# A change to a kernel

A Trainium2 kernel in Tile for eight cores. Each change is traced through the code before it is run; then its result is given, and at the end why.

## The inputs

From the reference program:

~~~python
D_MODEL = 1024
BATCH = 1
SEQ = 512
DEPTH = 2
MIX_WIDTH = D_MODEL
A_HEADS = 6
A_QK_DIM = 32
A_V_DIM = 2 * A_QK_DIM
A_WIDTH = A_HEADS * A_V_DIM
POOL_WINDOWS = (2, 4, 8, 16)
POOL_GROUP_DIM = 64
POOL_GROUPS = len(POOL_WINDOWS)
POOL_WIDTH = POOL_GROUPS * POOL_GROUP_DIM
C_HEADS = 6
C_KV_GROUPS = 2
C_HEADS_PER_GROUP = C_HEADS // C_KV_GROUPS
C_HEAD_DIM = 64
C_WIDTH = C_HEADS * C_HEAD_DIM
C_KV_WIDTH = C_KV_GROUPS * C_HEAD_DIM
CMP_BLOCK = 32
CMP_STRIDE = 16
SEL_BLOCK = 64
N_SEL = 16
WINDOW = 512
N_BRANCH = 3
FORCED_SCORE = 1.0e4
D_FF = 4 * D_MODEL
ROPE_THETA = 10000.0
LN_EPS = 1e-5
RMS_EPS = 1e-6
ALPHA = (2 * DEPTH) ** 0.25
BETA = (8 * DEPTH) ** -0.25
Q_BLOCK = 128
NSA_Q_BLOCK = 64
N_IN = sum(IN_SPLITS)
kernel_name = "hymba_diffattn_pool_nsa_deepnorm"
_drawn_inputs = setup_float32
def setup_float32(seed: int = 0) -> dict:
    key = jax.random.key(0)
    ks = jax.random.split(key, 22)
    def nrm(k, shape, s):
        return jax.random.normal(k, shape, jnp.float32) * s
    return {
        'x': nrm(ks[0], (BATCH, SEQ, D_MODEL), 1.0),
        'w_in': nrm(ks[1], (DEPTH, D_MODEL, N_IN), D_MODEL ** -0.5),
        'lam_q1': nrm(ks[2], (DEPTH, A_QK_DIM), 0.1),
        'lam_k1': nrm(ks[3], (DEPTH, A_QK_DIM), 0.1),
        'lam_q2': nrm(ks[4], (DEPTH, A_QK_DIM), 0.1),
        'lam_k2': nrm(ks[5], (DEPTH, A_QK_DIM), 0.1),
        'subln_g': 1.0 + nrm(ks[6], (DEPTH, A_V_DIM), 0.02),
        'w_pool': nrm(ks[7], (DEPTH, POOL_GROUPS, POOL_GROUP_DIM, POOL_GROUP_DIM), POOL_GROUP_DIM ** -0.5),
        'pool_scale': 1.0 + nrm(ks[8], (DEPTH, POOL_WIDTH), 0.1),
        'cmp_pe_k': nrm(ks[9], (DEPTH, CMP_BLOCK, C_HEAD_DIM), 0.1),
        'cmp_pe_v': nrm(ks[10], (DEPTH, CMP_BLOCK, C_HEAD_DIM), 0.1),
        'w_cmp_k': nrm(ks[11], (DEPTH, CMP_BLOCK, C_HEAD_DIM, C_HEAD_DIM), (CMP_BLOCK * C_HEAD_DIM) ** -0.5),
        'w_cmp_v': nrm(ks[12], (DEPTH, CMP_BLOCK, C_HEAD_DIM, C_HEAD_DIM), (CMP_BLOCK * C_HEAD_DIM) ** -0.5),
        'w_out': nrm(ks[13], (DEPTH, MIX_WIDTH, D_MODEL), BETA * MIX_WIDTH ** -0.5),
        'ln1_g': 1.0 + nrm(ks[14], (DEPTH, D_MODEL), 0.02),
        'ln1_b': nrm(ks[15], (DEPTH, D_MODEL), 0.02),
        'w_up': nrm(ks[16], (DEPTH, D_MODEL, D_FF), D_MODEL ** -0.5),
        'w_down': nrm(ks[17], (DEPTH, D_FF, D_MODEL), BETA * D_FF ** -0.5),
        'ln2_g': 1.0 + nrm(ks[18], (DEPTH, D_MODEL), 0.02),
        'ln2_b': nrm(ks[19], (DEPTH, D_MODEL), 0.02),
    }
def setup_float32(seed=0):
    import zlib
    import numpy as np
    out = dict(_drawn_inputs(seed))
    spreads = {}
    factors = {'lam_q1': 2.785,
     'lam_k1': 3.65,
     'lam_q2': 4.552,
     'subln_g': 8.0,
     'pool_scale': 2.735,
     'cmp_pe_k': 8.0,
     'cmp_pe_v': 3.469}
    for name, (base, spread) in spreads.items():
        noise = np.random.default_rng([zlib.crc32(name.encode()), seed]).standard_normal(out[name].shape)
        drawn = base * np.exp(spread * noise) if base else spread * noise
        out[name] = __import__('jax').numpy.asarray(drawn.astype(out[name].dtype))
    for name, factor in factors.items():
        out[name] = (out[name] * factor).astype(out[name].dtype)
    return out
def setup_inputs():
    return {k: jnp.asarray(v).astype(jnp.bfloat16) for k, v in setup_float32(0).items()}
~~~

## The kernel

This version passes the check below. Parts that the changes do not touch are left out, as marked.

~~~python
import math
import ml_dtypes
import numpy as np
from concourse import mybir
import concourse.bass as bass
BF = mybir.dt.bfloat16
F32 = mybir.dt.float32
AF = mybir.ActivationFunctionType
OP = mybir.AluOpType
AX = mybir.AxisListType
T = 512
D = 1024
DEPTH = 2
ALPHA = (2 * DEPTH) ** 0.25
LN_EPS = 1e-5
RMS_EPS = 1e-6
NEG = -1e30
BIG = 3.0e38
GROUPS = [list(range(8))]
def input_shard_spec():
    eight = ("core_a", "core_b", "hbm")
    return {
        "w_up": (None, None, eight),
        "w_down": (None, eight, None),
    }
class InOrder:
    def __init__(self, tc, eng):
        self._tc, self._eng = tc, eng
    def __getattr__(self, name):
        fn = getattr(self._eng, name)
        def call(*a, **k):
            ins = fn(*a, **k)
            self._tc.keep_in_program_order(ins)
            return ins
        return call
class Packer:
    def __init__(self):
        self.parts, self.off, self.w = [], {}, 0
    def add(self, name, arr):
        arr = np.asarray(arr, np.float32)
        arr = arr.reshape(arr.shape[0], arr.shape[1], -1) if arr.ndim > 2 else arr
        self.off[name] = (self.w, arr.shape[-1])
        self.parts.append(arr)
        self.w += arr.shape[-1]
    def array(self):
        return np.concatenate(self.parts, axis=-1)
def per_core_tables():
# ... lines 48 to 52 left out
    def tab(dim):
        inv = 1.0 / (10000.0 ** (np.arange(0, dim, 2, dtype=np.float64) / dim))
        ang = tq * inv[None, None, :]
        return np.cos(ang), np.sin(ang)
# ... lines 57 to 67 left out
        def tabh(dim):
            ang = th * (1.0 / (10000.0 ** (np.arange(0, dim, 2, dtype=np.float64) / dim)))[None, None, :]
            return np.cos(ang), np.sin(ang)
# ... lines 71 to 79 left out
    def mask(tqq, n):
        tk = (8 * np.arange(n)[None, :] + r).reshape(1, 1, 8 * n)
        return np.where(tk <= tqq, 0.0, NEG)
# ... lines 83 to 92 left out
    M = np.zeros((8, 128, 4, 4, 64), np.float32)
# ... lines 94 to 106 left out
def const_tables():
    pk = Packer()
    p = np.arange(128)
    pk.add("ident", np.eye(128, dtype=np.float32))
    pk.add("mA", (p[:, None] // 32 == np.arange(4)[None, :]).astype(np.float32))
    hh, qq = p // 64, p % 32
# ... lines 113 to 121 left out
def kernel(tc, ins, outs):
    nc = tc.nc
    out = outs[0]
    V, A, G, PE, SP = (InOrder(tc, e) for e in (nc.vector, nc.scalar, nc.gpsimd, nc.tensor, nc.sync))
# ... lines 126 to 132 left out
    with tc.sbuf_pool(name="sb", bufs=1) as sb, tc.sbuf_pool(name="wk", bufs=1) as wk, \
            tc.psum_pool(name="ps", bufs=1) as psp:
        cnt = [0]
        def S(shape, dt=BF, name=None):
            return sb.tile(shape, dt, name=name)
        BUFS = {"hs": 3, "ht": 3, "hu": 3, "KTh": 2, "gh": 2, "hr": 2, "xT": 2, "zb": 4, "xh": 2, "hid": 2, "part": 2, "lnt": 2, "lnst": 2, "lnjk": 2, "lnms": 2, "lnnv": 2, "lnrs": 2, "lny": 2,
                "sq": 2, "rst": 2, "Pt": 7, "PTC": 4, "PTA": 4, "Dg": 5, "rq": 4, "sm": 4, "rcp": 4}
        def W(shape, dt=BF, tag="w"):
            cnt[0] += 1
            return wk.tile(shape, dt, name=f"{tag}{cnt[0]}", tag=tag, bufs=BUFS.get(tag, 1))
        def P(nm, tag="S", dt=F32):
            cnt[0] += 1
            return psp.tile([128, 512 if dt == F32 else 1024], dt, name=f"P{nm}_{cnt[0]}", tag=f"b{tag}", bufs={"S": 3, "T": 3, "O": 2}[tag])
        ct = S([128, cb.shape[1]], name="ct")
        A.dma_start(out=ct[:], in_=cb_d[:, :])
        wdn = [S([128, 4, 1024], name="wdn")] * 2
        xs = wdn[0]
# ... lines 150 to 165 left out
        def side_loads():
            for l in range(DEPTH):
                A.dma_start(out=wg[:, l], in_=ins["w_in"][l].rearrange("(k p) c -> p k c", p=128)[:, :, 2560:2578])
            for k, nm in enumerate(("ln1_g", "ln1_b", "ln2_g", "ln2_b")):
                A.dma_start(out=lnv[:, k], in_=ins[nm][:, :].rearrange("l (n c) -> n l c", n=4))
        pct = S([128, pcb.shape[2]], name="pct")
        def C(name):
            o, w = co[name]
            return ct[:, o:o + w]
        def PC(name):
            o, w = pco[name]
            return pct[:, o:o + w]
        ident = C("ident")
        lamt = S([128, 4, 2, 32], name="lamt")
        prow = S([16, 64], name="prow")
        qrow = S([16, 128], name="qrow")
        wc = S([128, 2, 2, 4, 64], name="wc")
        invc = S([128, 2, 64], F32, name="invc")
# ... lines 184 to 186 left out
        lamc = S([128, 2], F32, name="lamc")
        G.memset(qrow[:], 0.0)
        def small_loads():
            SP.dma_start(out=pct[:], in_=pc_d[bass.ds(pid, 1)].rearrange("o p f -> (o p) f"))
            for kv, (pn, wn) in enumerate((("cmp_pe_k", "w_cmp_k"), ("cmp_pe_v", "w_cmp_v"))):
                wsrc = ins[wn][:, :, :, :].rearrange("l (a c) d e -> c d (l a) e", c=8)
                psrc = ins[pn][:, :, :].rearrange("l (a c) d -> c (l a) d", c=8)
                SP.dma_start(out=wc[0:64, kv].rearrange("p l a e -> p (l a) e"), in_=wsrc[bass.ds(pid, 1)].rearrange("o d a e -> (o d) a e"))
                SP.dma_start(out=prow[8 * kv:8 * kv + 8, :], in_=psrc[bass.ds(pid, 1)].rearrange("o a d -> (o a) d"))
        def param_loads():
            SP.dma_start(out=qrow[0:2, 0:64], in_=ins["subln_g"][:, :])
            SP.dma_start(out=qrow[2:6, :], in_=ins["pool_scale"][:, :].rearrange("l (a p) -> (l a) p", p=128))
            for k, nm in enumerate(("lam_q1", "lam_k1", "lam_q2", "lam_k2")):
                SP.dma_start(out=lamt[:, k].rearrange("p a b -> p (a b)"), in_=ins[nm][:, :].flatten().partition_broadcast(128))
        def more_loads():
            for l in range(DEPTH):
                for gp in range(2):
                    SP.dma_start(out=wpool[64 * gp:64 * gp + 64, l], in_=ins["w_pool"][l].rearrange("(a g) c d -> g c a d", g=2)[gp])
            SP.dma_start(out=pairM[:], in_=pair_d[:, :])
            SP.dma_start(out=invc[:].rearrange("p a b -> p (a b)"), in_=inv_d[bass.ds(pid, 1)].rearrange("o p f -> (o p) f"))
# ... lines 207 to 211 left out
        def gated(cell, o_ap, i_ap, gate):
            G.tensor_copy(cell, gate)
            SP.dma_start(out=o_ap, in_=i_ap)
        def load_wout(l, gate, *parts):
            w = ins["w_out"][l]
            for part in parts:
                if part < 2:
                    k0, k1 = ((0, 2), (2, 5))[part]
                    gated(wout[l][0:1, k0, 0:1], wout[l][:, k0:k1, :], w[128 * k0:128 * k1, :].rearrange("(k p) c -> p k c", p=128), gate)
                else:
                    for g in range(2):
                        r0 = 640 + 192 * g
                        gated(wout[l][64 * g:64 * g + 1, 5, 0:1], wout[l][64 * g:64 * g + 64, 5:8, :], w[r0:r0 + 192, :].rearrange("(j e) c -> e j c", e=64), gate)
        def load_ffn(l, gate, which=("up", "down")):
            for kk in range(2 if "up" in which else 0):
                gated(wup[l][0:1, 4 * kk, 0:1], wup[l][:, 4 * kk:4 * kk + 4], ins["w_up"][l].rearrange("(k p) c -> p k c", p=128)[:, 4 * kk:4 * kk + 4], gate)
            for kk in range(2 if "down" in which else 0):
                gated(wdn[l][0:1, 2 * kk, 0:1], wdn[l][:, 2 * kk:2 * kk + 2], ins["w_down"][l].rearrange("(k p) c -> p k c", p=128)[:, 2 * kk:2 * kk + 2], gate)
        def load_win1(gate, *pieces):
            src = ins["w_in"][1].rearrange("(k p) c -> p k c", p=128)
            for h, a, b in pieces:
                gated(w1[0:1, h, 0, a:a + 1], w1[:, h, :, a:b], src[:, :, 1280 * h + a:1280 * h + b], gate)
        VS = [S([128, 512], name=f"VS{l}") for l in range(DEPTH)]
        t1k = S([128, 384], name="t1k")
        t2k = S([128, 384], name="t2k")
        qC = S([128, 3, 2, 2, 32], name="qC")
        kcp = S([128, 2, 32], BF, name="kcp")
        epsl = S([128, 2], F32, name="epsl")
        V.memset(epsl[:, 0:1], LN_EPS)
# ... lines 241 to 245 left out
        PJ = S([128, 8, 160], name="PJ")
        KT = S([128, 8, 5, 64], name="KT")
        VL = S([128, 4, 512], name="VL")
        VH = S([128, 4, 384], name="VH")
        KC = S([128, 8, 64], BF, name="KC")
        XA = S([128, 8, 8, 64], name="XA")
        XF = [S([128, 8, 8, 32], name=f"XF{H}") for H in range(2)]
        RC = [S([128, 2, 1024], name=f"RC{H}") for H in range(2)]
        FIN = [t[:].rearrange("p r k i -> p r (k i)") for t in XF]
        shared = [t[:] for t in (PJ, KT, VL, VH, KC, *XF, *RC)]
        def transpose_x(zb, dst):
            pt = P("pt", "T", BF)
            for j in range(4):
                PE.transpose(pt[:, 128 * j:128 * j + 128], zb[:, 128 * j:128 * j + 128], ident)
            V.tensor_copy(dst[:].rearrange("p (n j) i -> p j n i", n=2), pt[:, 0:512].rearrange("p (j n i) -> p j n i", j=4, n=2))
        def keep_warm(n, src, tag="T"):
            wb = P("wb", tag)
            for _ in range(n):
                PE.matmul(wb[:], lhsT=src[:, 0:128], rhs=src, start=True, stop=True)
        def flat(t):
            return t[:].rearrange("p k i -> p (k i)")
        xT = W([128, 8, 64], tag="xT")
        small_loads()
        for j in range(4):
            keep_warm(1 - j // 2, ct[:, 0:512])
            for kh in range(2):
                pt = P("pt", "TTOTTOTO"[2 * j + kh], BF)
                for kk in range(4):
                    k = 4 * kh + kk
                    PE.transpose(pt[:, 128 * kk:128 * kk + 128], xs[:, j, 128 * k:128 * k + 128], ident)
                (V.tensor_copy if kh == 0 else A.copy)(XA[:, :, 4 * kh:4 * kh + 4, 16 * j:16 * j + 16].rearrange("p r k i -> p k r i"),
                                                       pt[:, 0:512].rearrange("p (k i r) -> p k r i", k=4, r=8))
# ... lines 278 to 281 left out
            def v4(ap, h):
                return ap.rearrange("p b (h e) -> p b h e", e=h)
# ... lines 284 to 289 left out
        class Norm:
            def __init__(self, acc, res, l, which):
                self.acc, self.res = acc, res
                self.g, self.b = lnp[:, l, 2 * which, :], lnp[:, l, 2 * which + 1, :]
            def s0(self):
                self.t = W([128, 256], F32, tag="lnt")
                self.st = W([128, 2], F32, tag="lnst")
                V.scalar_tensor_tensor(self.t[:], self.res, ALPHA, self.acc, OP.mult, OP.add, accum_out=self.st[:, 0:1])
                jk = W([128, 256], BF, tag="lnjk")
                A.activation(jk[:], self.t[:], AF.Square, accum_out=self.st[:, 1:2])
            def s1(self):
                self.pm = P("pm", "T")
                PE.matmul(self.pm[:, 0:2], lhsT=pairM[:], rhs=self.st[:], start=True, stop=True)
# ... lines 303 to 310 left out
            def s3(self):
                self.y = W([128, 256], BF, tag="lny")
                V.scalar_tensor_tensor(self.y[:], self.t[:], self.ms[:], self.g, OP.subtract, OP.mult)
            def s4(self):
                self.zb = W([128, 256], BF, tag="zb")
                V.scalar_tensor_tensor(self.zb[:], self.y[:], self.rs[:], self.b, OP.mult, OP.add)
                return self.zb[:]
            def s5(self, dst):
                pt = P("pt", "T", BF)
                for j in range(2):
                    PE.transpose(pt[:, 128 * j:128 * j + 128], self.zb[:, 128 * j:128 * j + 128], ident)
                V.tensor_copy(dst.rearrange("p (n j) i -> p j n i", n=4), pt[:, 0:256].rearrange("p (j n i) -> p j n i", j=2, n=4))
        with tc.collective(replica_groups=GROUPS, shared_outs=shared, sems=32) as cc:
            sem = iter(cc.sems)
            def send(*parts):
                s = next(sem)
                inc, dsts = 0, []
                for dst, src, pat in parts:
                    inc += cc.remote_dma_broadcast_einops(dst, src, remote_sem=s, **pat)
                    dsts.append(dst)
                cc.wait_inc(s, inc, acquire=dsts)
# ... lines 332 to 339 left out
            def gate_exp(pg):
                ge = W([128, 9], F32, tag="ge")
                V.tensor_scalar(ge[:], pg[:, 0:9], -1.0, 80.0, OP.mult, OP.min)
                A.activation(ge[:], ge[:], AF.Exp)
                return ge
            def gate_rec(ge):
                V.tensor_scalar(ge[:], ge[:], 1.0, None, OP.add)
                gates = W([128, 3, 3], F32, tag="gates")
                V.reciprocal(gates[:].rearrange("p j r -> p (j r)"), ge[:])
                V.tensor_tensor(gates[:, :, 0], gates[:, :, 0], PC("okr").to_broadcast([128, 3]), OP.mult)
                gb = W([128, 3, 3], tag="gateb")
                V.tensor_copy(gb[:].rearrange("p j r -> p (j r)"), gates[:].rearrange("p j r -> p (j r)"))
                return gates, gb
            def gate_c(gb):
                pgc = P("pgc", "T")
                for br in range(2):
                    for h in range(2):
                        PE.matmul(pgc[64 * br:64 * br + 64, 3 * h:3 * h + 3], lhsT=ident[:, 64 * h:64 * h + 64], rhs=gb[:, :, 1 + br], start=(h == 0), stop=(h == 1))
                gateC = W([128, 2, 3], F32, tag="gateC")
                V.tensor_copy(gateC[:].rearrange("p h j -> p (h j)"), pgc[:, 0:6])
                return gateC
            pjs = W([128, 8, 160], tag="pjs")
            pjb = [P("pj") for _ in range(3)]
            for n in range(2):
                for r in range(8):
                    b, o = r // 3, 160 * (r % 3)
                    for k in range(4 * n, 4 * n + 4):
                        for h in range(2):
                            PE.matmul(pjb[b][64 * h:64 * h + 64, o:o + 160], lhsT=XA[:, r, k, :], rhs=wT0[:, h, k, :],
                                      start=(r % 3 == 0 and k == 0), stop=(r in (2, 5, 7) and k == 7))
                    if n == 1 and r in (2, 5, 7):
                        dst = pjs[:, 3 * b:r + 1, :].rearrange("p r c -> p (r c)")
                        (A.copy if b != 1 else V.tensor_copy)(dst, pjb[b][:, 0:160 * (r % 3 + 1)])
            param_loads()
            send((PJ[:], pjs[:], dict(rearrange="R p S f -> S p R f")))
            for kv in range(2):
                G.tensor_copy(wc[64:128, kv].rearrange("p l a e -> p (l a e)"), wc[0:64, kv].rearrange("p l a e -> p (l a e)"))
            transpose_x(xb, xT)
            def norm_rows(k, tag):
                pl = P("pl", tag)
                PE.matmul(pl[:], lhsT=C("selN")[0:4, :], rhs=lnv[:, k].rearrange("n l c -> n (l c)"), start=True, stop=True)
                A.copy(lnp[:, :, k, :], pl[:].rearrange("p (l c) -> p l c", l=2))
            prx = P("prx", "O")
            for H in range(2):
                for m in range(4):
                    o = 64 * (m // 2) + 32 * H
                    PE.matmul(prx[32 * m:32 * m + 32, 256 * H:256 * H + 256], lhsT=ident[:, o:o + 32], rhs=xb[:, 256 * (m % 2):256 * (m % 2) + 256],
                              start=(H == 0), stop=(H == 1))
            A.copy(xr0[:].rearrange("p h c -> p (h c)"), prx[:])
            norm_rows(0, "O")
            ge = gate_exp(gate_matmul(0))
            for k in range(1, 4):
                norm_rows(k, "S")
            gcol = S([128, 2], F32, name="gcol")
            pscol = S([128, 2, 2], F32, name="pscol")
            lams = S([128, 2, 2], F32, name="lams")
            lame = S([128, 2, 2], F32, name="lame")
            def lambda_2():
                V.tensor_reduce(lams[:], lamp[:], AX.X, OP.add)
                A.activation(lame[:].rearrange("p a b -> p (a b)"), lams[:].rearrange("p a b -> p (a b)"), AF.Exp)
            def lambda_3():
                G.tensor_tensor(lamc[:], lame[:, 1, :], lame[:, 0, :], OP.subtract)
                for l in range(DEPTH):
                    li = 0.8 - 0.6 * math.exp(-0.3 * l)
                    G.tensor_scalar(lamc[:, l:l + 1], lamc[:, l:l + 1], -li, 1.0, OP.add, OP.mult)
                G.memset(lamc[0:32, :], 1.0)
                G.memset(lamc[64:96, :], 1.0)
            def lambda_4():
                for l in range(DEPTH):
                    li = 0.8 - 0.6 * math.exp(-0.3 * l)
                    for h in range(2):
                        V.tensor_scalar(gcol[64 * h:64 * h + 64, l:l + 1], ptq2[0:64, l:l + 1], 1.0 - li, None, OP.mult)
                V.tensor_copy(pscol[:].rearrange("p l a -> p (l a)"), ptq2[:, 2:6])
            ptq2 = P("ptq2", "T", BF)
            PE.transpose(ptq2[:, 0:16], qrow[:], ident[0:16, 0:16])
            class Head:
                def __init__(self):
                    self.w = {}
                def w_k(self, h, k):
                    if h == 0:
                        return ((0, w1[:, 0, k, 384:768]),)
                    w = w1[:, 1, k, 512:1280].rearrange("p (b t e) -> p b t e", t=2, e=128)
                    return ((0, w[:, 1:3, 0, :]), (256, w[:, 0, 0, :]))
                def w_q(self, h, k):
                    if h == 0:
                        return ((0, w1[:, 0, k, 0:384]),)
                    return ((0, w1[:, 1, k, 128:512].rearrange("p (g j e) -> p j g e", g=2, j=3)),)
                def proj(self, nm, H, ps=None):
                    ps = self.w[nm, H, "ps"] = P("p" + nm) if ps is None else ps
                    for kk in range(4):
                        ws = [(self.w_k if nm == "k" else self.w_q)(h, 4 * pa + kk) for pa in range(2) for h in range(2)]
                        for z in range(2):
                            for m, wl in enumerate(ws):
                                if z >= len(wl):
                                    continue
                                pa, h = m // 2, m % 2
                                o, rhs = wl[z]
                                n = 384 if len(wl) == 1 else (256, 128)[z]
                                r0 = 64 * h + 32 * pa
                                PE.matmul(ps[r0:r0 + 32, o:o + n], lhsT=xT[:, 4 * pa + kk, 32 * H:32 * H + 32], rhs=rhs,
                                          start=(kk == 0 and z == 0), stop=(kk == 3 and z == len(wl) - 1))
                def copy(self, nm, H):
                    t = self.w[nm, H] = W([128, 384], tag="hs")
                    A.copy(t[:], self.w[nm, H, "ps"][:, 0:384])
                    self.w[nm, H, 1], self.w[nm, H, 2] = W([128, 384], tag="ht"), W([128, 384], tag="hu")
                def rope(self, nm, H, h, e1=V):
                    r = slice(64 * h, 64 * h + 64)
                    rope_mul(self.w[nm, H][r, :].unsqueeze(1), 64 * h, (32, 64)[h], PC(f"cos{nm}{H}"), PC(f"sin{nm}{H}"),
                             self.w[nm, H, 1][r, :].unsqueeze(1), self.w[nm, H, 2][r, :].unsqueeze(1), e1, V)
                def fold(self, nm, H, bank, t, cols, o, first, last):
                    for i in (1, 2):
                        PE.matmul(bank[:, o:o + cols.stop - cols.start], lhsT=self.w[nm, H, i][:, 128 * t:128 * t + 128], rhs=C("eyeA")[:, cols],
                                  start=(first and i == 1), stop=(last and i == 2))
                def keys_t(self, H):
                    ptk = P("ptk", "T")
                    for t in range(3):
                        self.fold("k", H, ptk, t, slice(0, 64), 64 * t, t == 0, t == 2)
                    kts = W([128, 6, 32], tag="KTh")
                    A.copy(kts[:].rearrange("p a b -> p (a b)"), ptk[:, 0:192])
                    send((KT1[:, H], kts[:, 0:5, :], dict(repeat="R p a b -> S p R a b")))
                    if H == 0:
                        load_wout(1, kts[0:1, 0, 0:1], 2)
                    G.tensor_copy(self.kvT[:, 0, 32 * H:32 * H + 32], kts[:, 5, :])
                def queries_t(self, H):
                    ptq = [P("ptq", "T"), P("ptq", "T")]
                    for s_ in range(2):
                        for t in range(3):
                            self.fold("q", H, ptq[s_], t, slice(32 * s_, 32 * s_ + 32), 32 * t, t == 0, t == 2)
                    V.tensor_tensor(self.qA[:, :, H], ptq[0][:, 0:96].rearrange("p (t q) -> p t q", t=3).unsqueeze(2).to_broadcast([128, 3, 4, 32]),
                                    C("mA").unsqueeze(1).unsqueeze(3).to_broadcast([128, 3, 4, 32]), OP.mult)
                    for g in range(2):
                        r = slice(64 * g, 64 * g + 64)
                        A.copy(qC[r, :, H, g, :], ptq[1][r, 0:96].rearrange("p (t q) -> p t q", t=3))
                def values(self, ks, pv):
                    for k in ks:
                        w = w1[:, 1, k, 512:1280].rearrange("p (b t e) -> p b t e", t=2, e=128)
                        PE.matmul(pv[0:64, 0:512], lhsT=xT[:, k, :], rhs=w1[:, 0, k, 768:1280], start=(k == 0), stop=(k == 7))
                        PE.matmul(pv[64:128, 0:256], lhsT=xT[:, k, :], rhs=w[:, 1:3, 1, :], start=(k == 0), stop=False)
                        PE.matmul(pv[64:128, 256:384], lhsT=xT[:, k, :], rhs=w1[:, 1, k, 0:128], start=False, stop=False)
                        PE.matmul(pv[64:128, 384:512], lhsT=xT[:, k, :], rhs=w[:, 0, 1, :], start=False, stop=(k == 7))
                def gate_mm(self, H):
                    pg = self.w["g", H] = P("pgt", "T")
                    wr = wg[:, 1].rearrange("p k (g j r) -> p k g j r", g=2, j=3)
                    for k in range(8):
                        for br in range(2):
                            for g in range(2):
                                o = 32 * (2 * br + g)
                                PE.matmul(pg[o:o + 32, 0:3], lhsT=xT[:, k, 32 * H:32 * H + 32], rhs=wr[:, k, g, :, 1 + br], start=(k == 0), stop=(H == 0 and k == 7))
                    for k in range(8 if H == 1 else 0):
                        for half in range(2):
                            for g in range(2):
                                o = 32 * (2 * half + g)
                                PE.matmul(pg[o:o + 32, 3:6], lhsT=xT[:, k, 32 * half:32 * half + 32], rhs=wr[:, k, g, :, 0], start=False, stop=(k == 7))
                def gate_exp(self, H):
                    ge = self.w["e", H] = W([128, 6], F32, tag="gh")
                    n = 3 + 3 * H
                    V.tensor_scalar(ge[:, 0:n], self.w["g", H][:, 0:n], -1.0, 80.0, OP.mult, OP.min)
                    A.activation(ge[:, 0:n], ge[:, 0:n], AF.Exp)
                def gate_rec(self, H):
                    ge, n = self.w["e", H], 3 + 3 * H
                    V.tensor_scalar(ge[:, 0:n], ge[:, 0:n], 1.0, None, OP.add)
                    V.reciprocal(self.gs[:, 3 * H:3 * H + n], ge[:, 0:n])
                    if H == 1:
                        V.tensor_tensor(self.gs[:, 6:9], self.gs[:, 6:9], PC("okr").to_broadcast([128, 3]), OP.mult)
                def start(self):
                    self.kvT = W([128, 2, 64], tag="kvT")
                    self.qA = W([128, 3, 2, 4, 32], tag="qA")
                    self.gs = W([128, 9], F32, tag="gs")
            KT1 = KT[:].rearrange("p r a b -> p (r a b)").rearrange("p (h r a b) -> p h r a b", h=2, r=8, a=5)
            hd = Head()
            xres = [xr0[:, 0, :], xr0[:, 1, :]]
            for l in range(DEPTH):
                def keys(ka, ksw):
                    rope_mul(ka, 0, 32, PC("cosk"), PC("sink"), t1k[0:64, 0:384].unsqueeze(1), t2k[0:64, 0:384].unsqueeze(1), V, V)
                    rope_mul(ksw, 64, 64, PC("cosk"), PC("sink"), t1k[64:128, 0:256].rearrange("p (a e) -> p a e", a=2),
                             t2k[64:128, 0:256].rearrange("p (a e) -> p a e", a=2), V, V)
                def keys_t():
                    ptk = P("ptk", "T")
                    for t in range(3):
                        for i, tt in enumerate((t1k, t2k)):
                            PE.matmul(ptk[:, 128 * t:128 * t + 128], lhsT=tt[:, 128 * t:128 * t + 128], rhs=ident, start=(t == 0 and i == 0), stop=(t == 2 and i == 1))
                    KTs = W([128, 5, 64], tag="KTs")
                    V.tensor_copy(KTs[:].rearrange("p a b -> p (a b)"), ptk[:, 0:320])
                    send((KT[:], KTs[:], dict(repeat="R p a b -> S p R a b")))
                if l == 0:
                    t1q = W([128, 384], tag="t1q")
                    t2q = W([128, 384], tag="t2q")
                    qcp = W([128, 384], tag="qcp")
                def queries(qa, qc):
                    rope_mul(qa, 0, 32, PC("cosq"), PC("sinq"), t1q[0:64, :].unsqueeze(1), t2q[0:64, :].unsqueeze(1), V, V)
                    rope_mul(qc.unsqueeze(1), 64, 64, PC("cosq"), PC("sinq"), t1q[64:128, :].unsqueeze(1), t2q[64:128, :].unsqueeze(1), G, V)
                qA = W([128, 3, 2, 4, 32], tag="qA") if l == 0 else hd.qA
                def queries_t():
                    ptq = [P("ptq", "T"), P("ptq", "T")]
                    for s_ in range(2):
                        for t in range(3):
                            for i, tt in enumerate((t1q, t2q)):
                                PE.matmul(ptq[s_][:, 64 * t:64 * t + 64], lhsT=tt[:, 128 * t:128 * t + 128], rhs=ident[:, 64 * s_:64 * s_ + 64],
                                          start=(t == 0 and i == 0), stop=(t == 2 and i == 1))
                    def spread(h):
                        q3 = ptq[0][:, 0:192].rearrange("p (t h q) -> p h t q", t=3, h=2)[:, h]
                        V.tensor_tensor(qA[:, :, h], q3.unsqueeze(2).to_broadcast([128, 3, 4, 32]), C("mA").unsqueeze(1).unsqueeze(3).to_broadcast([128, 3, 4, 32]), OP.mult)
                    spread(0)
                    return spread, ptq[1][:, 0:192].rearrange("p (t q) -> p t q", t=3)
                def queries_c(q4):
                    for g in range(2):
                        r = slice(64 * g, 64 * g + 64)
                        A.copy(qC[r, :, :, g, :], q4[r, :, :].rearrange("p t (h q) -> p t h q", h=2))
                def compressed(kcm, vcm):
                    c1 = W([128, 128], tag="c1")
                    c2 = W([128, 128], tag="c2")
                    rope_mul(kcm.unsqueeze(1), 64, 64, PC("cosk"), PC("sink"), c1[64:128, :].unsqueeze(1), c2[64:128, :].unsqueeze(1), V, V)
                    return c1, c2, vcm
                def compressed_t(c1, c2, vcm):
                    ptc = P("ptc", "T")
                    i64 = ident[64:128, 64:128]
                    PE.matmul(ptc[:, 64:128], lhsT=vcm, rhs=i64, start=True, stop=False)
                    PE.matmul(ptc[:, 0:64], lhsT=c1[64:128, :], rhs=i64, start=False, stop=False)
                    PE.matmul(ptc[:, 0:64], lhsT=c2[64:128, :], rhs=i64, start=False, stop=True)
                    kvT = W([128, 2, 64], tag="kvT")
                    A.copy(kvT[:].rearrange("p a b -> p (a b)"), ptc[:, 0:128])
                    return kvT
                def compressed_mm(kvT):
                    pkc = P("pkc", "T")
                    for g in range(2):
                        lo = 64 * g
                        for kv in range(2):
                            kv2 = kvT[lo:lo + 64, kv, :].rearrange("p (n t) -> p t n", t=2)
                            for a in range(4):
                                PE.matmul(pkc[lo:lo + 64, 32 * kv:32 * kv + 31], lhsT=wc[lo:lo + 64, kv, l, a, :], rhs=kv2[:, a % 2, a // 2:a // 2 + 31],
                                          start=(kv == 0 and a == 0), stop=(kv == 1 and a == 3))
                    return pkc
                def compressed_m(pkc):
                    for kv in range(2):
                        V.tensor_scalar(kcp[:, kv, 0:31], pkc[:, 32 * kv:32 * kv + 31], pec[:, 2 * kv + l:2 * kv + l + 1], None, OP.add)
                    send((KC[:], kcp[:].rearrange("p a b -> p (a b)"), dict(repeat="R p f -> S p R f")))
                vpat = dict(repeat="R (k j) c -> S (R j) k c", sizes={"j": 16})
                VSl = VS[l]
                if l == 0:
                    PJf = PJ[:].rearrange("p r c -> p (r c)")
                    keys(PJf[0:64, 384:768].unsqueeze(1), PJf[64:128, 768:1280].rearrange("p (a w) -> p a w", a=2)[:, :, 0:128])
                    keys_t()
                    ptp = P("ptp", "T", BF)
                    PE.transpose(ptp[0:64, 0:16], prow[:], ident[0:16, 0:16])
                    prT = S([128, 16], name="prT")
                    for h in range(2):
                        V.tensor_copy(prT[64 * h:64 * h + 64, :], ptp[0:64, 0:16])
                    load_wout(0, pjs[0:1, 7, 0:1], 0)
                    more_loads()
                    keep_warm(4, ct[:, 0:512], "O")
                    A.copy(qcp[64:128, :].rearrange("p (j g e) -> p g j e", g=2, j=3), PJf[64:128, 128:512].rearrange("p (g j e) -> p g j e", g=2, j=3))
                    queries(PJf[0:64, 0:384].unsqueeze(1), qcp[64:128, :])
                    A.copy(VSl[64:128, 0:256].rearrange("p (a w) -> p a w", a=2), PJf[64:128, 768:1280].rearrange("p (a w) -> p a w", a=2)[:, :, 128:256])
                    A.copy(VSl[64:128, 256:384], PJf[64:128, 0:128])
                    cargs = compressed(PJf[64:128, 512:640], PJf[64:128, 640:768])
                    send((VL[:], PJf[0:64, 768:1280], vpat), (VH[:], VSl[64:128, 0:384], vpat))
                    for k in range(2):
                        G.tensor_tensor(lamp[:, k], lamt[:, 2 * k], lamt[:, 2 * k + 1], OP.mult)
                    gates, gb = gate_rec(ge)
                    kvT = compressed_t(*cargs)
                    spread, q4 = queries_t()
                    lambda_2()
                else:
                    hd.proj("k", 1)
                    hd.copy("k", 1)
                if l == 0:
                    lambda_3()
                    queries_c(q4)
                def early_0():
                    scale_masks()
                    compressed_m(pkc)
                def early_2():
                    if l == 0:
                        load_wout(l, kcp[0:1, 0, 0:1], 1, 2)
                    load_ffn(l, kcp[0:1, 0, 0:1])
                    if l == 0:
                        load_win1(kcp[0:1, 0, 0:1], (0, 384, 768))
                eyeL = W([128, 64], tag="eyeL")
                if l == 1:
                    pq, pv = P("pq", "O"), P("pv", "O")
                oH = [P("oH", "O"), P("oH", "O")]
                tiles = [(kind, x, H) for H in range(2) for kind in "AC" for x in range(3)]
                st = {}
                OFF = (0, 128, 256, 384)
                def gt():
                    return gates
                def scale_masks():
                    G.tensor_scalar(eyeL[:], C("eyeA"), lamc[:, l:l + 1], 1.0, OP.mult, OP.mult)
                def stage_s(i):
                    kind, x, H = tiles[i]
                    ps = P("s")
                    nk = (32, 64)[H]
                    sv = ps[:, 0:8 * nk]
                    def kt(a):
                        if l == 0:
                            return KT[:, :, a, 0:nk]
                        return KT1[:, 0, :, a, :] if H == 0 else KT1[:, :, :, a, :].rearrange("p h r i -> p r h i")
                    if kind == "A":
                        PE.matmul(sv, lhsT=qA[:, x, H].rearrange("p u q -> p (u q)"), rhs=kt(2 * x), start=True, stop=True)
                    else:
                        for br in range(2):
                            PE.matmul(sv[64 * br:64 * br + 64, :], lhsT=qC[:, x, H].rearrange("p g q -> p (g q)"), rhs=kt(1 + 2 * br), start=True, stop=True)
                    st[i] = (sv, nk, PC(("mLo", "mHi")[H]))
                def stage_e(i):
                    sv, nk, mask = st[i]
                    nm = W([128, 1], F32, tag="rq")
                    V.tensor_tensor_reduce(out=sv, in0=sv, in1=mask, scale=-1.0, scalar=BIG, op0=OP.add, op1=OP.min, accum_out=nm[:])
                    Pt = W([128, 4, 8, 16], tag="Pt")
                    sm = W([128, 1], F32, tag="sm")
                    A.activation(Pt[:, 0:nk // 16].rearrange("p k r a -> p r k a"), sv.rearrange("p (r k a) -> p r k a", r=8, a=16), AF.Exp, scale=-1.0, bias=nm[:], accum_out=sm[:])
                    st[i] = (Pt, sm)
                def stage_d(i):
                    kind, x, H = tiles[i]
                    Pt, sm = st[i]
                    rg = W([128, 1], F32, tag="rcp")
                    V.reciprocal(rg[:], sm[:])
                    Dg = W([128, 128], tag="Dg")
                    if kind == "A":
                        G.tensor_scalar(Dg[:, 0:64], eyeL[:], rg[:], 1.0, OP.mult, OP.mult)
                    else:
                        (V if i in (5, 10, 11) else G).tensor_scalar(Dg[:], ident, rg[:], gt()[1][:, H, x:x + 1], OP.mult, OP.mult)
                    st[i] = (Pt, Dg)
                def stage_t(i):
                    kind, x, H = tiles[i]
                    Pt, Dg = st[i]
                    pt = P("t", "T")
                    nkt = 2 + 2 * H
                    if kind == "A":
                        n = 64 * nkt
                        for kt in range(nkt):
                            PE.matmul(pt[:, 64 * kt:64 * kt + 64], lhsT=Pt[:, kt].rearrange("p r a -> p (r a)"), rhs=Dg[:, 0:64], start=(kt == 0), stop=(kt == nkt - 1))
                        dst = W([128, 256], tag="PTA")
                    else:
                        n = 128 * nkt - 64
                        d3 = Dg[:].rearrange("p (u q) -> p u q", u=4)
                        for kt in range(nkt):
                            rhs, w = (d3[:, :, 16:32], 64) if kt == nkt - 1 else (d3, 128)
                            PE.matmul(pt[:, OFF[kt]:OFF[kt] + w].rearrange("p (u q) -> p u q", u=4), lhsT=Pt[:, kt].rearrange("p r a -> p (r a)"), rhs=rhs,
                                      start=(kt == 0), stop=(kt == nkt - 1))
                        dst = W([128, 448], tag="PTC")
                    st[i] = (pt, dst, n)
                def stage_v(i):
                    pt, dst, n = st[i]
                    (A.copy if i in (3, 5, 6, 9, 10, 11) else V.tensor_copy)(dst[:, 0:n], pt[:, 0:n])
                    st[i] = dst
# ... lines 685 to 712 left out
                def rms_1(H):
                    sq = bk["sq", H] = W([128, 96], tag="sq")
                    A.activation(sq[:], oH[H][:, 0:96], AF.Square)
                def rms_2(H):
                    bk["ms", H] = P("pms", "T")
                    PE.matmul(bk["ms", H][:, 0:96], lhsT=C("bones"), rhs=bk["sq", H][:], start=True, stop=True)
                def rms_2b(H):
                    rst = bk["rst", H] = W([128, 96], F32, tag="rst")
                    A.activation(rst[:], bk["ms", H][:, 0:96], AF.Ln, bias=epsl[:, 1:2])
                    A.activation(rst[:], rst[:], AF.Exp, scale=-0.5)
                def rms_3(H):
                    V.scalar_tensor_tensor(mixT[:, H, 0:3, :].rearrange("p a q -> p (a q)"), oH[H][:, 0:96], gcol[:, l:l + 1], bk["rst", H][:], OP.mult, OP.mult)
                def mix_c(H):
                    V.tensor_copy(mixT[:, H, 5:8, :].rearrange("p a q -> p (a q)"), oH[H][:, 96:192])
                def cmp_s():
                    bk["ks"] = P("pks", "T")
                    for r in range(8):
                        PE.matmul(bk["ks"][:, 0:64], lhsT=ident, rhs=KC[:, r, :], start=(r == 0), stop=(r == 7))
                    A.copy(kcs[:], bk["ks"][:, 0:64])
                def cmp_1():
                    bk["sc"], bk["vc"] = P("psc", "T"), P("pvc", "T")
                    for j in range(3):
                        PE.matmul(bk["sc"][:, 32 * j:32 * j + 32], lhsT=qC[:, j].rearrange("p h g q -> p (h g q)"), rhs=kcs[:, 0:32], start=(j == 0), stop=(j == 2))
                    PE.matmul(bk["vc"][0:32, 0:128], lhsT=kcs[:, 32:64], rhs=ident, start=True, stop=True)
                def cmp_2():
                    V.tensor_tensor(sx[:], bk["sc"][:, 0:96].rearrange("p (j n) -> p j n", j=3), PC("mCmp").unsqueeze(1).to_broadcast([128, 3, 32]), OP.add)
                    V.tensor_reduce(ncm[:], sx[:], AX.X, OP.max, negate=True)
                    A.copy(vcT[:], bk["vc"][0:32, 0:128])
                def cmp_3():
                    G.tensor_tensor(sx[:], sx[:], ncm[:].unsqueeze(2).to_broadcast([128, 3, 32]), OP.add)
                def cmp_4():
                    A.activation(pce[:].rearrange("p j n -> p (j n)"), sx[:].rearrange("p j n -> p (j n)"), AF.Exp)
                def cmp_5():
                    V.tensor_reduce(cs[:], pce[:], AX.X, OP.add)
                    V.reciprocal(cs[:], cs[:])
                    G.tensor_tensor(cs[:], cs[:], gt()[0][:, :, 0], OP.mult)
                    G.tensor_tensor(pcw[:], pce[:], cs[:].unsqueeze(2).to_broadcast([128, 3, 32]), OP.mult)
                def cmp_6():
                    bk["tw"] = P("ptw", "T")
                    for j in range(3):
                        PE.matmul(bk["tw"][0:32, 128 * j:128 * j + 128], lhsT=pcw[:, j, :], rhs=ident, start=(j == 0), stop=(j == 2))
                def cmp_7(H):
                    V.tensor_copy(pwT[:, :, H].rearrange("p j g q -> p j (g q)"), bk["tw"][0:32, 0:384].rearrange("p (j h x) -> p h j x", j=3, h=2)[:, H])
                def cmp_8(H):
                    for g in range(2):
                        PE.matmul(oH[H][64 * g:64 * g + 64, 96:192], lhsT=vcT[:, 64 * g:64 * g + 64], rhs=pwT[:, :, H, g, :], start=False, stop=True)
# ... lines 759 to 766 left out
                def pool_2():
                    V.tensor_tensor(yT[:], bk["py"][:, 0:128].rearrange("p (a q) -> p a q", a=2), invc[:], OP.mult)
                def pool_3():
                    bk["pb"] = pb = P("pb", "T")
                    for gp in range(2):
                        for pr in range(2):
                            r = slice(64 * gp, 64 * gp + 64)
                            PE.matmul(pb[r, 64 * pr:64 * pr + 64], lhsT=wpool[r, l, pr, :], rhs=yT[r, pr, :], start=(pr == 0), stop=(pr == 1))
                def pool_4():
                    for pr in range(2):
                        V.tensor_scalar(mixT[:, :, 3 + pr, :], bk["pb"][:, 64 * pr:64 * pr + 64].rearrange("p (h q) -> p h q", h=2), pscol[:, l, pr:pr + 1], None, OP.mult)
                po = {}
                def out_proj(H, ks):
                    if H not in po:
                        po[H] = P("po")
                    for k in ks:
                        for n in range(4):
                            PE.matmul(po[H][32 * n:32 * n + 32, 0:256], lhsT=mixT[:, H, k, :], rhs=wout[l][:, k, 256 * n:256 * n + 256], start=(k == 3), stop=(k == (7, 2)[H]))
                qf = qA[:].rearrange("p t h u q -> p (t h u q)")
                def spare(n, bank, lo=192, **flags):
                    for _ in range(n):
                        PE.matmul(bank[:, lo:lo + 256], lhsT=qf[:, 0:128], rhs=qf[:, 0:256], **flags)
                OPEN = dict(start=False, stop=False)
                def warm(n):
                    spare(n, oH[1], start=True, stop=True)
                def lead():
                    stage_s(0)
                    stage_s(1)
                    hd.proj("q", 1, pq)
                    scale_masks()
                    stage_e(0)
                    hd.copy("q", 1)
                    stage_e(1)
                    hd.rope("k", 1, 0)
                    hd.rope("k", 1, 1)
                    hd.rope("q", 1, 1, G)
                    hd.values(range(4), pv)
                    stage_s(2)
                    stage_d(0)
                    hd.keys_t(1)
                    stage_d(1)
                    stage_s(3)
                    hd.values(range(4, 6), pv)
                    stage_e(2)
                    hd.rope("q", 1, 0)
                    stage_t(0)
                    hd.values(range(6, 8), pv)
                    A.copy(VSl[:], pv[:])
                    stage_e(3)
                    stage_v(0)
                    stage_d(2)
                    hd.queries_t(1)
                    send((VL[:], VSl[0:64, :], vpat), (VH[:], VSl[64:128, 0:384], vpat))
                    stage_s(4)
                    stage_t(1)
                    stage_s(5)
                    warm(3)
                    stage_e(4)
                    stage_v(1)
                    stage_d(3)
                    ptc = P("ptc", "T")
                    PE.matmul(ptc[:, 0:64], lhsT=VSl[64:128, 384:512], rhs=ident[64:128, 64:128], start=True, stop=True)
                    A.copy(hd.kvT[:, 1, :], ptc[:, 0:64])
                    stage_e(5)
                    stage_t(2)
                    stage_s(6)
                    pkc = compressed_mm(hd.kvT)
                    hd.gate_mm(1)
                    stage_d(4)
                    stage_e(6)
                    compressed_m(pkc)
                    stage_s(7)
                    stage_d(5)
                    stage_v(2)
                    stage_t(3)
                    stage_v(3)
                    hd.gate_exp(1)
                    warm(4)
                if l == 0:
                    stage_s(0)
                    for i in range(6):
                        stage_s(i + 1)
                        stage_e(i)
                        if i >= 2:
                            stage_d(i - 2)
                        if i >= 4:
                            stage_v(i - 4)
                        if i >= 3:
                            stage_t(i - 3)
                        if i == 0:
                            spread(1)
                            pec = S([128, 4], F32, name="pec")
                            pk0 = P("pk0", "T")
                            for g in range(2):
                                r = slice(64 * g, 64 * g + 64)
                                for c4 in range(4):
                                    kv, ll = c4 // 2, c4 % 2
                                    for a in range(4):
                                        col = 8 * kv + 4 * ll + a
                                        PE.matmul(pk0[r, c4:c4 + 1], lhsT=wc[r, kv, ll, a, :], rhs=prT[r, col:col + 1], start=(c4 == 0 and a == 0), stop=(c4 == 3 and a == 3))
                            V.tensor_copy(pec[:], pk0[:, 0:4])
                            pkc = compressed_mm(kvT)
                            early_0()
                        if i == 1:
                            gates = gates, gate_c(gb)
                        if i == 3:
                            lambda_4()
                        if i == 2:
                            early_2()
                        if i < 4:
                            keep_warm(1, ct[:, 0:512])
                        else:
                            warm(1)
                else:
                    gates = hd.gs[:, 6:9].unsqueeze(2), hd.gs[:, 0:6].rearrange("p (h j) -> p h j", h=2)
                    lead()
                stage_pv(0)
                if l == 0:
                    cmp_s()
                    stage_s(7)
                    stage_e(6)
                    stage_d(4)
                    stage_d(5)
                    stage_v(2)
                    stage_t(3)
                    stage_v(3)
                stage_pv(1)
                if l == 1:
                    cmp_s()
                stage_s(8)
                stage_e(7)
                if l == 1:
                    early_2()
                    hd.gate_rec(1)
                stage_t(4)
                stage_v(4)
                pool_1()
                stage_pv(2)
                cmp_1()
                pool_2()
                rms_1(0)
                stage_t(5)
                stage_v(5)
                stage_pv(3)
                stage_s(9)
                stage_e(8)
                cmp_2()
                cmp_3()
                stage_d(6)
                warm(2)
                stage_pv(4)
                rms_2(0)
                cmp_4()
                stage_pv(5)
                stage_s(10)
                stage_e(9)
                cmp_5()
                stage_d(7)
                rms_2b(0)
                stage_t(6)
                stage_v(6)
                pool_3()
                warm(2)
                cmp_6()
                stage_s(11)
                stage_e(10)
                cmp_7(0)
                rms_3(0)
                pool_4()
                warm(1)
                cmp_8(0)
                stage_d(8)
# ... lines 939 to 989 left out
                def r3(ap):
                    return ap.rearrange("p (r t a) -> p r t a", t=2, r=8)
                def up(H, f):
                    u = P("up", "S" if f < 3 else "O")[:, 0:256]
                    for k in range(8):
                        PE.matmul(u, lhsT=wup[l][:, k, 128 * f:128 * f + 128], rhs=XF[H][:, :, k, :], start=(k == 0), stop=(k == 7))
                    return u
                def act(H, f, u):
                    hr = W([128, 256], F32, tag="hr")
                    A.activation(hr[:], u, AF.Relu)
                    V.tensor_tensor(hid[H][:, f, :].rearrange("p (t r a) -> p r t a", t=2, r=8), r3(hr[:]), r3(u), OP.mult)
# ... lines 1001 to 1019 left out
                def reduce(H):
                    pr_ = P("pr", "O")
                    for t in range(2):
                        for n in range(4):
                            PE.matmul(pr_[32 * n:32 * n + 32, 0:256], lhsT=sel[:, t, :], rhs=RC[H][:, t, 256 * n:256 * n + 256], start=(t == 0), stop=(t == 1))
                    return pr_[:, 0:256]
# ... lines 1026 to 1072 left out
                if not last:
                    hd.rope("k", 0, 1)
                    keep_warm(2, RC[1][:, 1, 0:512])
                n2[1].s1()
                if not last:
                    hd.rope("q", 0, 0)
                    keep_warm(2, RC[1][:, 1, 0:512])
                    hd.keys_t(0)
                    hd.gate_mm(0)
                    keep_warm(2, RC[1][:, 1, 0:512])
                n2[1].s2()
                n2[1].s3()
# ... lines 1085 to 1101 left out
~~~

## The check

Each version is built for the chip and then run in the instruction-level simulator with its race detector on. The run must end, and the outputs must be finite and agree with the reference within bounds. A version can fail by a data race, a semaphore race, a deadlock, NaN or inf, wrong values, a read of memory that it has not written, or a refusal by the build. The simulator fills memory that was never written with NaN and refuses most reads of bytes that still belong to an earlier tile. Tile gives a tile its slot at its first write; tiles of one tag take their slots in the order in which the code first writes them, while other ready work may be reordered; a deadlock over slots is found when the kernel is built.

## Change 1, to the kernel above

~~~diff
--- before.py
+++ after.py
@@ -540,6 +540,7 @@
                         q3 = ptq[0][:, 0:192].rearrange("p (t h q) -> p h t q", t=3, h=2)[:, h]
                         V.tensor_tensor(qA[:, :, h], q3.unsqueeze(2).to_broadcast([128, 3, 4, 32]), C("mA").unsqueeze(1).unsqueeze(3).to_broadcast([128, 3, 4, 32]), OP.mult)
                     spread(0)
+                    keep_warm(2, ct[:, 0:512], "O")
                     return spread, ptq[1][:, 0:192].rearrange("p (t q) -> p t q", t=3)
                 def queries_c(q4):
                     for g in range(2):
@@ -596,6 +597,7 @@
                     for k in range(2):
                         G.tensor_tensor(lamp[:, k], lamt[:, 2 * k], lamt[:, 2 * k + 1], OP.mult)
                     gates, gb = gate_rec(ge)
+                    keep_warm(2, ct[:, 0:512], "O")
                     kvT = compressed_t(*cargs)
                     spread, q4 = queries_t()
                     lambda_2()
@@ -607,7 +609,6 @@
                     queries_c(q4)
                 def early_0():
                     scale_masks()
-                    compressed_m(pkc)
                 def early_2():
                     if l == 0:
                         load_wout(l, kcp[0:1, 0, 0:1], 1, 2)
@@ -855,6 +856,8 @@
                             stage_t(i - 3)
                         if i == 0:
                             spread(1)
+                            early_0()
+                        if i == 1:
                             pec = S([128, 4], F32, name="pec")
                             pk0 = P("pk0", "T")
                             for g in range(2):
@@ -864,14 +867,13 @@
                                     for a in range(4):
                                         col = 8 * kv + 4 * ll + a
                                         PE.matmul(pk0[r, c4:c4 + 1], lhsT=wc[r, kv, ll, a, :], rhs=prT[r, col:col + 1], start=(c4 == 0 and a == 0), stop=(c4 == 3 and a == 3))
-                            V.tensor_copy(pec[:], pk0[:, 0:4])
                             pkc = compressed_mm(kvT)
-                            early_0()
-                        if i == 1:
                             gates = gates, gate_c(gb)
                         if i == 3:
                             lambda_4()
                         if i == 2:
+                            V.tensor_copy(pec[:], pk0[:, 0:4])
+                            compressed_m(pkc)
                             early_2()
                         if i < 4:
                             keep_warm(1, ct[:, 0:512])
~~~

### Trace

1. Hunks in order.
   - (a) `queries_t`: adds `keep_warm(2, ct[:, 0:512], "O")`, one PSUM tile of tag `bO` (2 slots) and two PE matmuls.
   - (b) l == 0 setup: another such call between `gate_rec` and `compressed_t`.
   - (c) `early_0` loses `compressed_m(pkc)`.
   - (d) Trip i=0: `early_0()` now follows `spread(1)`. The `pec`/`pk0` block moves to i=1.
   - (e) Trip i=1: writes `pk0`, `pkc`, then `pgc`, all tag `bT` (3 slots). The read `V.tensor_copy(pec[:], pk0[:, 0:4])` and `compressed_m(pkc)` move to i=2, before `early_2()`.

2. (a), (b): do the added warm tiles starve tag `bO`? Each writes its own bank with `start=True` over the full 512 columns and has no reader. Earlier `bO` tiles are `prx` (read by `A.copy`), the `norm_rows(0, "O")` tile (read by `A.copy`) and the existing `keep_warm(4, ..., "O")`. `oH` is created later and first written later (`warm` at i=4, or `stage_pv`). Every earlier `bO` tile ends with an access that precedes, so each slot comes back. Operands are bf16 `ct` in SBUF, 128 by 512 output, one bank: legal under the Trainium skill's PSUM page. This closes.

3. (c), (d): does `early_0` at i=0 lack an input? It runs `scale_masks`, which reads `C("eyeA")` and `lamc[:, l:l+1]`. `lambda_3()` writes `lamc` before the loop, on the same engine G. `eyeL` is first read in `stage_d(0)` at i=2. This closes.

4. (e), names: `pec` is allocated at i=1 and written at i=2 before `compressed_m` reads it. `pk0` and `pkc` are Python names that survive the trip. `kcp[0:1, 0, 0:1]`, the gate in `early_2()`, is written by `compressed_m(pkc)` just above it. The send order remains PJ, KT, VL/VH, KC, so `next(sem)` hands out the same entries. This closes.

5. (e), slots: which `bT` tiles are live as i=1 begins?
   - `ptq2 = P("ptq2", "T", BF)` is written by `PE.transpose(ptq2[:, 0:16], qrow[:], ...)` ahead of the layer loop. Its readers are in `lambda_4`: the `gcol` scalars and `V.tensor_copy(pscol..., ptq2[:, 2:6])`. `lambda_4()` is called at i == 3, so one of three slots is held through i=1 and i=2.
   - `ptc` is released by the `kvT` copy. `ptq[0]` is released by `spread(1)` at i=0, `ptq[1]` by `queries_c`.
   - The warm tile of i=0 is finished after its own matmul.
   So at the start of i=1 `ptq2` holds one slot, and two can become free.

6. Trip i=1 on PE: `stage_s(2)` (tag `bS`), then the `pk0` matmuls take the second slot, and `compressed_mm(kvT)` writes `pkc` into the third. Then `gate_c(gb)` makes `pgc = P("pgc", "T")` and its first matmul needs a fourth slot. What can release one?
   - `pk0`: its only reader is `V.tensor_copy(pec[:], pk0[:, 0:4])`, at i=2.
   - `pkc`: its readers are the two `V.tensor_scalar(kcp...)` in `compressed_m`, at i=2.
   - `ptq2`: `lambda_4`, on V, at i=3.
   All three are V instructions in later trips.

7. Can V reach one of them without `pgc`? `gate_c` ends, at i=1, with `V.tensor_copy(gateC[:]..., pgc[:, 0:6])`, which reads `pgc`. `V` is `InOrder(tc, nc.vector)`, and each call does `self._tc.keep_in_program_order(ins)`. So the `pec` copy of i=2 stays behind the `gateC` copy of i=1. The `gateC` copy waits for the `pgc` matmuls, these wait for a slot, and the slot waits for the `pec` copy. The cycle is closed.

8. Could reordering break it? PE is wrapped in `InOrder` too, and tiles of a tag are first written in code order, so `pgc` cannot go ahead of `pk0` and `pkc`. Does the old code have the same count? There, `pec` and `compressed_m` at i=0 read `pk0` and `pkc` before the next `bT` tile, so `ptq2` plus two sufficed, and `pgc` found room. The margin of exactly one tile is what the move consumes.

9. Remaining places: the `keep_warm` at i=1 is another `bT` request, behind `pgc`, and changes nothing. `stage_e(2)` and `stage_d(0)` add no release of `bT`. `stage_pv` and `pool_1` are left out, but run after the loop and cannot free these slots earlier.

10. Weighing: the warm calls, gates and sends close. The one fault is certain on every schedule: four live `bT` tiles against three slots, with every release behind the V instruction that needs the fourth. The forecast is a deadlock over PSUM slots, found while the kernel is built.

Verdict before the run: it deadlocks (chance of passing: 3 in 100).

### Result

The version deadlocked.

~~~text
concourse.bass_interp.DeadlockException: Deadlock detected!
Tile Ppgc_70_629 (needed by I-630, InstMatmult from kernel.py::32) is waiting for a slot of tag 'bT' of pool 'ps' (bufs=3); all of that tag's slots are held by Ppk0_68_579, Ppkc_69_612, Pptq2_26_443.
If the tiles on a line above must be live at the same time, raise bufs= for their tag or give some of them another tag.
Core 0, ins I-631, InstMatmult from kernel.py::32 deadlocked waiting for instruction I-630, InstMatmult from kernel.py::32 to start in instruction I-631
Core 0, ins I-632, InstMatmult from kernel.py::32 deadlocked waiting for instruction I-631, InstMatmult from kernel.py::32 to start in instruction I-632
Core 0, ins I-635, InstTensorCopy from kernel.py::32 deadlocked waiting for instruction I-633, InstMatmult from kernels/tile_own
~~~

## Trying a fix

Steps 6 and 7 found it: `Ppgc` is the fourth `bT` tile beside `Ppk0`, `Ppkc` and `Pptq2`, with bufs=3. The repair must keep `pgc` out of `bT`; tag `bO` has finished tiles only at i=1, so the moved reads can stay at i=2.

~~~diff
--- before.py
+++ after.py
@@ -352,5 +352,5 @@
                 return gates, gb
             def gate_c(gb):
-                pgc = P("pgc", "T")
+                pgc = P("pgc", "O")
                 for br in range(2):
                     for h in range(2):
~~~

`pgc` takes a finished `bO` slot, and the `gateC` copy frees it before `warm` first writes `oH[1]` at i=4. The `keep_warm` of i=1 still asks for a fourth `bT` slot, but V reaches the `pec` copy through `stage_e(2)` and `stage_d(0)`, whose inputs precede that warm matmul on PE, so it only waits. The remaining risk is a fault hidden behind the first, in the later reads or in left-out lines. Chance of passing: 88 in 100.

The patched version passed the check.

The run confirms that `pgc` in tag `bO` removes the deadlock; no chip ran the patched version. The patch cures the fault and keeps every moved line of the change. The first write of `oH` may now wait for the `gateC` copy. "The repair must keep `pgc` out of `bT`" says too much: by the printed lines, `gate_c(gb)` after `compressed_m(pkc)` at `i == 2` would break the cycle too, though that version was not run. The `keep_warm` at i=1 still waits for the `pec` copy.

## Why change 1 failed

Tile gives a PSUM slot back only after all accesses of the tile in it, so a tile whose reader stands behind the waiting tile's own reader in an in-order queue can never free its slot for the waiting tile, which then needs another slot of the tag to come free; here all three were held in this way. Before the change `pk0` and `pkc` were read in trip 0, ahead of `pgc`, which left `ptq2` as the one long-held tile of the tag.

On a chip. The build stops while the instructions are being ordered, so no program exists and nothing reaches a chip.

The trace in hindsight. Steps 5 to 7 decided it: the held `ptq2`, the fourth tile and the in-order V queue, and they hold. One statement is incomplete: step 2's list of earlier `bO` tiles leaves out the three `pt` tiles that `"TTOTTOTO"[2 * j + kh]` gives to that tag. `V.tensor_copy` or `A.copy` reads each of them well before the added calls, so the closing of step 2 stands. The result answers step 8's question whether reordering could break the cycle: it did not. Step 9 is right that the `keep_warm` of i=1 changes nothing in the failing version. It asks for a `bT` slot while `ptq2`, `pk0` and `pkc` hold all three in the patched version as well, but there the `pec` copy does not wait for it, so it is only held up. Step 9 set `stage_pv` and `pool_1` aside as left out, and the finding does not rest on them. The closings of the warm calls, `early_0` and the names agree with the patched version, which keeps those lines.

To carry over. When a change moves the reader of a PSUM tile to a later trip, count every tile of that tag live across the move, including one written long before the loop, and check whether the in-order engine that frees them first needs the new tile.
